# A change to a kernel

A Trainium2 kernel in raw Bass. Each change is traced through the code before it is run; then its result is given, and at the end why.

## The inputs

From the reference program:

~~~python
D_MODEL = 1024
BATCH = 1
SEQ = 256
DEPTH = 2
HEAD_DIM = 64
A_Q_HEADS = 8
A_KV_HEADS = 2
A_GROUP = A_Q_HEADS // A_KV_HEADS
WINDOW = 128
BLOCK = 128
ROPE_THETA = 500000.0
ROPE_DIM = HEAD_DIM // 4
A_WIDTH = A_Q_HEADS * HEAD_DIM
KV_WIDTH = A_KV_HEADS * HEAD_DIM
B_GROUPS = 8
B_GROUP_DIM = 64
B_WIDTH = B_GROUPS * B_GROUP_DIM
CHUNK = 128
EVEN_IN_WIDTH = A_WIDTH + 2 * KV_WIDTH + 2 * B_WIDTH
EVEN_MIX_WIDTH = A_WIDTH + B_WIDTH
POOL_WINDOWS = (2, 4, 8, 16)
POOL_GROUPS = len(POOL_WINDOWS)
POOL_WIDTH = D_MODEL
POOL_GROUP_DIM = POOL_WIDTH // POOL_GROUPS
MEM_LEN = 256
X_HEADS = 4
X_HEAD_DIM = D_MODEL // X_HEADS
N_EXPERTS = 16
N_EXPERT_GROUPS = 4
EXPERTS_PER_GROUP = N_EXPERTS // N_EXPERT_GROUPS
TOP_K = 2
D_EXPERT = D_MODEL // 2
ALPHA = (2.0 * DEPTH) ** 0.25
BETA = (8.0 * DEPTH) ** -0.25
LN_EPS = 1e-5
GRID_W = 64
CTX_LEN = 256
N_MIXERS = 3
Q_BLOCK = 128
ROPE_BASE = 10000.0
NORM_EPS = 1e-6
DIFF_DH = 64
DIFF_HEADS = D_MODEL // (2 * DIFF_DH)
def setup_inputs(seed=0):
    out = dict(first_inputs(seed))
    for name, value in second_inputs(seed + 1).items():
        if name != "x":
            out[name + "_2"] = value
    return out
def setup_inputs(seed=0):
    import zlib
    import numpy as np
    out = dict(_drawn_inputs(seed))
    spreads = {}
    factors = {'l0_sinks': 8.0,
     'l0_sgu_ln_b': 5.392,
     'ada_b_2': 3.25,
     'norm1_g_2': 8.0,
     'norm2_g_2': 6.848,
     'diff_q_norm_2': 8.0,
     'diff_k_norm_2': 8.0,
     'diff_lambda_q1_2': 64.0,
     'diff_lambda_k1_2': 64.0,
     'diff_lambda_q2_2': 8.0,
     'diff_lambda_k2_2': 8.0,
     'diff_subln_2': 8.0,
     'gqa_q_norm_2': 8.0,
     'gqa_k_norm_2': 8.0}
    for name, (base, spread) in spreads.items():
        noise = np.random.default_rng([zlib.crc32(name.encode()), seed]).standard_normal(out[name].shape)
        drawn = base * np.exp(spread * noise) if base else spread * noise
        out[name] = jnp.asarray(drawn.astype(out[name].dtype))
    for name, factor in factors.items():
        out[name] = (out[name] * factor).astype(out[name].dtype)
    return out
~~~

## The kernel

This version passes the check below. Parts that the changes do not touch are left out, as marked.

~~~python
from contextlib import ExitStack
import math
import numpy as np
import concourse.bass as bass
from concourse import mybir
F32 = mybir.dt.float32
F32R = mybir.dt.float32r
I32 = mybir.dt.int32
ACT = mybir.ActivationFunctionType
ALU = mybir.AluOpType
AXX = mybir.AxisListType.X
P = 128
TOK = 256
NT = TOK // P
D = 1024
KC = D // P
TILE = 2048
RAW, RING = 4, 4
# ... lines 19 to 35 left out
T_IOTA, T_FOLD = 384, 448
PAIR = dict(made=2, slots=2, gu=8, hidden=8, down=4, spread=2)
def gated_tiles(n_f):
    return n_f + n_f // 2
TOTAL = (2 * 24
         + 12 + 4 + gated_tiles(F_FFN // P) + 2
# ... lines 42 to 48 stand in the diff
MOE_AT = [N_MOD + 16 + gated_tiles(F_FFN // P) + 2 + 7 + 20]
MOE_AT.append(MOE_AT[0] + MOE_TILES + 5 + 20)
def by_vector(n):
    return n < N_MOD and n % 2 == 1 or any(0 <= n - at - 2 < MOE_TILES - 3 and n % 2 == at % 2 for at in MOE_AT)
def lo_count(n):
    mine = sum(by_vector(j) for j in range(n + 1))
    return (True, mine) if by_vector(n) else (False, n + 1 - mine)
class Count:
    STRIDE = dict(tile=LOOP_TILES, wb=8, gu=8)
# ... lines 58 to 61 left out
    def get(self, name):
        return self.n.get(name, 0)
    def add(self, name, k=1):
        self.n[name] = self.get(name) + k
    def at(self, name, offset=0):
# ... lines 67 to 70 left out
    def lo(self, n, moe):
# ... lines 72 to 76 left out
    def leave(self, iterations):
        self.i = None
        for name, stride in self.stride.items():
            gone = self.get(name) - self.entered.get(name, 0)
            assert gone in (0, stride), (name, gone)
# ... lines 82 to 85 left out
def build(nc, A, out):
    ctx = ExitStack()
    with ctx:
        def sb(name, shape, dt=F32):
            return ctx.enter_context(nc.sbuf_tensor(name, shape, dt))
        def sem(name):
            return ctx.enter_context(nc.semaphore(name))
        def dram(name, shape):
            return nc.dram_tensor(name, shape, F32, kind="Internal").ap()
        raw = sb("raw", [P, RAW, TILE])
        w_hi = sb("w_hi", [P, RING, TILE], F32R)
        w_lo = sb("w_lo", [P, RING, TILE], F32R)
        X = sb("X", [P, NT, D])
        at_hi = sb("at_hi", [P, KC, TOK], F32R)
        at_lo = sb("at_lo", [P, KC, TOK], F32R)
# ... lines 101 to 103 left out
        KT = sb("KT", [P, KC, 512])
        V = sb("V", [P, 4, D])
        QT = sb("QT", [P, KC, TOK])
        PB = sb("PB", [P, 4, 512])
        PT = sb("PT", [P, 2, 4, TOK])
        PRM = sb("PRM", [P, 2, D])
# ... lines 110 to 114 left out
        affA = sb("affA", [P, KC])
        bc = sb("bc", [P, B_COLS])
        rw = sb("rw", [P, KC, N_EXP])
        rw_hi = sb("rw_hi", [P, KC, N_EXP], F32R)
        rw_lo = sb("rw_lo", [P, KC, N_EXP], F32R)
        cond = sb("cond", [P, 2, KC])
        cond_hi = sb("cond_hi", [P, KC, 2], F32R)
        cond_lo = sb("cond_lo", [P, KC, 2], F32R)
# ... lines 123 to 133 left out
        PS = ctx.enter_context(nc.psum_tensor("PS", [P, 8, 512], F32))
        mods_d = dram("mods_d", (2, 12 * D))
        kd_d, vd_d = dram("kd_d", (P, KC, TOK)), dram("vd_d", (P, NT, D))
        kg_d, vg_d = dram("kg_d", (P, 2, TOK)), dram("vg_d", (P, NT, TOK))
        raw_landed = [sem(f"raw_landed{i}") for i in range(RAW)]
# ... lines 139 to 142 left out
        wb_full, wb_freed = sem("wb_full"), sem("wb_freed")
        y_freed = sem("y_freed")
# ... lines 145 to 171 left out
        out_done = sem("out_done")
        PBf = PB[:, :, :].rearrange("p a b -> p (a b)")
        KTf = KT[:, :, :].rearrange("p a b -> p (a b)")
        Vf = V[:, :, :].rearrange("p a b -> p (a b)")
        PTf = PT[:, :, :, :].rearrange("p a b c -> p (a b c)")
# ... lines 177 to 184 stand in the diff
        WT = QTf[:, 1024:2048].rearrange("p (g t) -> p g t", g=8)
        cbc = KTf.rearrange("p (e t) -> p e t", t=TOK)
        silu_buf = PBf[:, 0:512].rearrange("p (s t) -> p s t", s=2)
        he_buf = PBf[:, 512:1024].rearrange("p (s t) -> p s t", s=2)
        xe = [t[:, :, :].rearrange("p a (b s) -> p (a b) s", s=P) for t in (he_hi, he_lo)]
# ... lines 190 to 199 left out
        def gate_of(cnd, layer, part):
            lo = layer * 6 * D + part * D
            return mods_d[cnd:cnd + 1, lo:lo + D].rearrange("a d -> (a d)").partition_broadcast(P)
# ... lines 203 to 205 left out
        for part in (2, 5):
            prm_loads.append([(0, gate_of(1, 0, part))])
        prm_loads.append([(0, (A["l0_sgu_ln_g"], A["l0_sgu_ln_b"]))])
        for layer in (0, 1):
            for n in (1, 2, 3):
                prm_loads.append([(0, rowb(A[f"l{layer}_ln{n}_g"])), (1, rowb(A[f"l{layer}_ln{n}_b"]))])
        for layer in (0, 1):
            for part in (2, 5):
                prm_loads.append([(0, gate_of(0, layer, part))])
        ada = [A["ada_w_2"][i] for i in range(2)]
# ... lines 216 to 241 left out
        for layer, rows in enumerate(mod_rows):
            col0 = layer * 6 * D
            for buf, at, n in rows:
                loads.append((buf[0:2, at:at + n], bias[col0:col0 + n].partition_broadcast(2)))
                col0 += n
        assert len(loads) == N_COLIN + N_SETUP
        block = ctx.enter_context(nc.Block())
        @block.sync
        def _(sp):
            c = Count()
            def load(pieces, moe=False):
                n = c.get("tile")
                slot = n % RAW
                if n >= RAW:
                    vector, value = c.lo(n - RAW, moe)
                    sp.wait_ge(lo_done_v if vector else lo_done, value)
                for dst, src in pieces(raw[:, slot, :]):
                    sp.dma_start(dst, src).then_inc(raw_landed[slot], 16)
                c.add("tile")
            def cols512(w, n0):
                for h in range(2):
# ... lines 263 to 266 left out
                    load(pieces)
            def cols256(w, n0):
# ... lines 269 to 272 left out
                load(pieces)
            def gated(gate, up, down, n_f, moe=False):
                def gu(q, f):
                    def pieces(t):
                        v = t.rearrange("p (g k n) -> p g k n", g=2, n=P)
                        return [(v[:, g, :, :], w(q, f).rearrange("(k p) n -> p k n", p=P))
                                for g, w in enumerate((gate, up))]
                    load(pieces, moe)
                def dn(q, f):
# ... lines 282 to 284 left out
                    load(pieces, moe)
# ... lines 286 to 306 left out
            def moe(layer):
                g, u, dw = (A[f"l{layer}_e_{s}"] for s in ("gate", "up", "down"))
                nf = F_EXPERT // P
                def part(w):
                    return lambda q, f: w[q * 2 + f // nf, :, (f % nf) * P:(f % nf + 1) * P]
                def down(q, f):
                    return dw[q * 2 + f // nf, (f % nf) * P:(f % nf + 1) * P, :]
                assert c.get("tile") == MOE_AT[layer]
                gated(part(g), part(u), down, N_EXP * nf, True)
            def gemm(w, n0, n1):
                for n in range(n0, n1, 512):
                    cols512(w, n)
# ... lines 319 to 330 stand in the diff
            gemm(gqa_in, D, D + 512)
            for layer in range(2):
                if layer == 0:
                    gemm(A["l0_w_in"], 0, 1536)
                    cols256(A["l0_w_in"], 1536)
                else:
                    gemm(A["l1_w_in"], 0, D)
                    pw = A["l1_pool_w"].rearrange("g (c p) d -> p g c d", p=P)
                    load(lambda t: [(t.rearrange("p (g c d) -> p g c d", g=4, c=2)[:, :, j, :], pw[:, :, j, :])
                                    for j in range(2)])
                gemm(A[f"l{layer}_w_out"], 0, D)
                by256(A[f"l{layer}_xkv"], 0, D)
                gemm(A[f"l{layer}_xkv"], D, 2 * D)
                by256(A[f"l{layer}_xq"], 0, D)
                gemm(A[f"l{layer}_xo"], 0, D)
                moe(layer)
            gemm(diff_in, 0, 3 * D)
            gemm(diff_out, 0, D)
            ffn(0)
            gemm(gqa_in, 0, D + 512)
            gemm(gqa_out, 0, D)
            ffn(1)
            assert c.get("tile") == TOTAL
# ... lines 354 to 359 left out
        def _(pool):
            c = Count()
            def lo():
                n = c.get("tile")
                if not by_vector(n):
                    pool.wait_ge(hi_done, c.at("tile", 1))
                    nc.gpsimd.tensor_tensor(w_lo[:, n % RING, :], raw[:, n % RAW, :],
                                            w_hi[:, n % RING, :].bitcast(F32), ALU.subtract).then_inc(lo_done, 1)
                c.add("tile")
            def lo_until(end, head=0):
                for _ in range(head):
                    lo()
                loops = (end - c.get("tile")) // LOOP_TILES
                with pool.Fori(0, loops) as i:
                    c.enter(i)
                    for _ in range(LOOP_TILES):
                        lo()
                    c.leave(loops)
                while c.get("tile") < end:
                    lo()
            lo_until(N_MOD)
# ... lines 381 to 385 left out
        def _(pe):
            c = Count()
            def tile_wait(moe=False):
                vector, value = c.lo(c.get("tile"), moe)
# ... lines 390 to 395 left out
            def wb_wait():
                if c.get("wb") >= 4:
                    pe.wait_ge(wb_freed, c.at("wb", -3))
                bank = PS[:, 4 + c.get("wb") % 4, :]
                c.add("wb")
                return bank
            def y_wait(pairs=1):
                if c.get("y") + pairs > 2:
                    pe.wait_ge(y_freed, c.get("y") + pairs - 2)
                at = c.get("y")
                c.add("y", pairs)
                return at % 2
            def parts(dst, s_hi, s_lo, m_hi, m_lo, first, last):
                pe.matmul(dst, s_hi, m_hi, start=first, stop=False)
                pe.matmul(dst, s_hi, m_lo, start=False, stop=False)
                return pe.matmul(dst, s_lo, m_hi, start=False, stop=last)
            def at_wait():
                pe.wait_ge(wb_freed, c.at("wb"))
# ... lines 414 to 416 left out
            def to_at(src):
                for t in range(NT):
                    transpose_src()
                    for h in range(2):
                        bank = wb_wait()
# ... lines 422 to 426 left out
            def gemm(groups, width=512):
                for _ in range(groups):
                    pair = y_wait()
                    tiles = width * KC // TILE
                    for h in range(tiles):
                        hi, lo = tile_wait()
                        nk = KC // tiles
                        for kk in range(nk):
                            k = h * nk + kk
                            for t in range(NT):
                                ins = parts(PS[:, 2 * pair + t, 0:width],
                                            at_hi[:, k, t * P:(t + 1) * P], at_lo[:, k, t * P:(t + 1) * P],
                                            hi[:, kk * width:(kk + 1) * width], lo[:, kk * width:(kk + 1) * width],
                                            k == 0, k == KC - 1)
                        tile_end(ins)
            def gemm_t(tiles):
                for _ in range(tiles):
                    bank = wb_wait()
                    hi, lo = tile_wait()
                    for m in range(2):
                        for k in range(KC):
                            at = k * 256 + m * P
                            ins = parts(bank[:, m * TOK:(m + 1) * TOK], hi[:, at:at + P], lo[:, at:at + P],
                                        at_hi[:, k, :], at_lo[:, k, :], k == 0, k == KC - 1)
                    tile_end(ins)
            def gated(n_f, moe=False):
                pair = y_wait(2)
                def gu():
                    bank = wb_wait()
                    hi, lo = tile_wait(moe)
                    for g in range(2):
                        for k in range(KC):
                            at = (g * KC + k) * P
                            ins = parts(bank[:, g * TOK:(g + 1) * TOK], hi[:, at:at + P], lo[:, at:at + P],
                                        at_hi[:, k, :], at_lo[:, k, :], k == 0, k == KC - 1)
                    tile_end(ins)
                def dn(first, last):
                    c.add("gu", 2)
                    pe.wait_ge(he_ready, c.at("gu"))
                    hi, lo = tile_wait(moe)
                    f0 = (c.get("gu") - 2) % 4
                    for j in range(2):
                        for t in range(NT):
                            s_hi = he_hi[:, f0 + j, t * P:(t + 1) * P]
                            s_lo = he_lo[:, f0 + j, t * P:(t + 1) * P]
                            for n in range(2):
                                at = j * D + n * 512
                                ins = parts(PS[:, 2 * ((pair + n) % 2) + t, :], s_hi, s_lo, hi[:, at:at + 512],
                                            lo[:, at:at + 512], first and j == 0, last and j == 1)
# ... lines 476 to 479 left out
                def step(first=False):
                    gu()
                    gu()
                    dn(first, False)
# ... lines 484 to 492 left out
            def attention(n, s_groups, scores, n_chunks, pv):
                pe.wait_ge(y_freed, c.get("y"))
                pe.wait_ge(wb_freed, c.get("wb"))
                def transposed(i):
# ... lines 497 to 500 left out
                    bank = PS[:, 1 + 2 * (c.get("t") % 2), :]
# ... lines 502 to 507 left out
                base = c.get("t")
                for it in range(n + 3):
                    if it < n:
                        for g in range(s_groups):
                            bank = wb_wait()
# ... lines 513 to 515 left out
                    if 0 <= it - 3 < n:
                        pe.wait_ge(t_freed, base + it - 2)
                        pv(it - 3)
                pe.wait_ge(t_freed, c.get("t"))
            def o_bank():
                pair = y_wait()
                return PS[:, 2 * pair, :]
            def to_cols(srcs):
                for at in range(0, len(srcs), 4):
                    bank = wb_wait()
                    for j, s in enumerate(srcs[at:at + 4]):
                        ins = pe.transpose(bank[:, j * P:(j + 1) * P], s, ident[:, :])
                    ins.then_inc(wb_full, 1)
            pe.wait_ge(colin_landed, 16 * N_COLIN)
            bank = wb_wait()
            pe.transpose(bank[:, 0:C_ROWS], colin[0:C_ROWS, :], ident[0:C_ROWS, 0:C_ROWS]).then_inc(wb_full, 1)
            transpose_src()
            def mod_cols(layer):
# ... lines 534 to 547 stand in the diff
            def diff(path):
                nk = TOK * (1 + path)
                to_at(H)
                gemm(6)
                for t in range(NT):
                    transpose_src()
# ... lines 554 to 572 left out
                gemm(2)
                to_at(H)
                gated(F_FFN // P)
            def gqa_kv_cols(t, first):
                return [H[:, t, first + j * P:first + (j + 1) * P] for j in range(2)]
# ... lines 578 to 580 left out
            gemm(1)
# ... lines 582 to 584 left out
            def cross(layer):
                to_at(H)
                gemm_t(4)
                gemm(2)
# ... lines 589 to 608 left out
                pe.wait_ge(y_freed, c.get("y"))
                gemm(2)
            def moe(layer):
                to_at(X)
                bank = wb_wait()
                for k in range(KC):
                    ins = parts(bank[0:N_EXP, 0:TOK], rw_hi[:, k, :], rw_lo[:, k, :], at_hi[:, k, :], at_lo[:, k, :],
                                k == 0, k == KC - 1)
                ins.then_inc(wb_full, 1)
                transpose_src()
                bank = wb_wait()
# ... lines 620 to 624 left out
                bank = wb_wait()
                upto, ones = TAB[:, 256:384], TAB[:, 383:384].to_broadcast([P, P])
                for at, pairs in enumerate((((upto, 0),), ((ones, 0), (upto, 1)), ((ones, 0), (ones, 1)))):
                    for j, (w, t) in enumerate(pairs):
# ... lines 629 to 639 left out
            def experts_gathered(layer):
# ... lines 641 to 643 left out
                pair = y_wait(2)
                def y_bank(n, t):
                    return PS[:, 2 * ((pair + n) % 2) + t, :]
                def slots():
# ... lines 648 to 650 left out
                    for k in range(KC):
                        for t in range(NT):
                            ins = pe.matmul(PS[:, 6, k * SLOTS:(k + 1) * SLOTS], X[:, t, k * P:(k + 1) * P],
                                            onehot[:, p, t, 0:SLOTS], start=t == 0, stop=t == NT - 1)
                    ins.then_inc(g["x_full"], 1)
                    for t in range(NT):
                        pe.matmul(PS[:, 7, TOK:TOK + 1], onehot[:, p, t, :], rt[:, 10, t, 2 * p + 1:2 * p + 2],
                                  start=t == 0, stop=t == NT - 1)
                    for t in range(NT):
                        ins = pe.matmul(PS[:, 7, t * P:(t + 1) * P], onehot[:, p, t, :], ident[:, :], start=True, stop=True)
                    ins.then_inc(g["map_full"], 1)
                def gu():
                    n = q.get("gu")
                    hi, lo = tile_wait(True)
# ... lines 665 to 669 left out
                    for k in range(KC):
                        for w in (hi, lo):
                            ins = pe.matmul(PS[:, 4 + n % 2, 0:2 * P], xe[n // 4 % 2][:, k, :],
                                            w.rearrange("p (g k n) -> p g k n", g=2, n=P)[:, :, k, :],
                                            start=k == 0 and w is hi, stop=k == KC - 1 and w is lo)
                    tile_end(ins)
                    q.add("gu")
                def hidden():
# ... lines 678 to 680 left out
                    for j in range(2):
                        at = 2 * P + j * SLOTS
                        ins = pe.matmul(PS[:, 4 + n % 2, at:at + SLOTS], gu_rows[:, n % 2, j * P:(j + 1) * P],
                                        TAB[:, T_FOLD:T_FOLD + SLOTS], start=True, stop=True)
                    ins.then_inc(g["hidden_full"], 1)
                def down():
# ... lines 687 to 693 left out
                    hi, lo = tile_wait(True)
                    for j in range(2):
                        for m in range(2):
                            at = j * D + m * 512
                            for w in (hi, lo):
                                ins = pe.matmul(PS[:, 6 + m, :], hid[:, (2 * n + j) % 4, :], w[:, at:at + 512],
                                                start=n % 2 == 0 and j == 0 and w is hi,
                                                stop=n % 2 == 1 and j == 1 and w is lo)
                    tile_end(ins)
                def spread(last=False):
# ... lines 704 to 706 left out
                    for part in range(2):
                        for t in range(NT):
                            for m in range(2):
                                ins = pe.matmul(y_bank(m, t), slot_map[:, p, t * P:(t + 1) * P],
                                                o_parts[part][:, m * 512:(m + 1) * 512], start=False,
                                                stop=last and part == 1)
# ... lines 713 to 723 left out
                pe.wait_ge(wb_freed, c.get("wb"))
# ... lines 725 to 745 left out
                spread(last=True).then_inc(g["y_full"], 1)
                pe.sem_inc(wb_full, N_EXP // 2)
            def experts_dense():
                for e2 in range(N_EXP // 2):
                    bank = wb_wait()
# ... lines 751 to 757 left out
            for layer in range(2):
                to_at(X)
                if layer == 0:
# ... lines 761 to 787 left out
                    pe.wait_ge(y_freed, c.get("y"))
                    for t in range(NT):
                        transpose_src()
                        bank = wb_wait()
# ... lines 792 to 799 left out
                else:
# ... lines 801 to 803 left out
                    for j2 in range(4):
                        bank = wb_wait()
# ... lines 806 to 811 left out
                    hi, lo = tile_wait()
                    for g in range(4):
                        bank = wb_wait()
# ... lines 815 to 848 left out
            pe.wait_ge(y_freed, c.get("y"))
# ... lines 850 to 853 left out
        def _(act):
            c = Count()
            def split():
# ... lines 857 to 859 left out
                act.wait_ge(raw_landed[n % RAW], use if i is None else i * (32 * LOOP_TILES // RAW) + use)
# ... lines 861 to 863 left out
                nc.scalar.activation(w_hi[:, n % RING, :], raw[:, n % RAW, :], ACT.Copy).then_inc(hi_done, 1)
# ... lines 865 to 868 left out
            def tiles(n):
                for _ in range(n):
                    c.add("tile")
                    ahead()
# ... lines 873 to 876 left out
            def bank():
                b = PS[:, 4 + c.get("wb") % 4, :]
                c.add("wb")
                return b
# ... lines 881 to 929 left out
            def gated(n_f, moe):
                def gu():
# ... lines 932 to 941 left out
                    else:
                        act.wait_ge(wb_freed, c.at("wb"))
# ... lines 944 to 953 left out
                with act.Fori(0, loops) as i:
# ... lines 955 to 958 left out
                    assert c.get("split") - before[0] == LOOP_TILES
# ... lines 960 to 965 left out
            def attention(n, s_groups, nk, kind, scale, o_at=None, evac=None, chunks=None):
# ... lines 967 to 982 left out
                def copy_t(i):
# ... lines 984 to 986 left out
                    b = PS[:, 1 + 2 * ((c.get("t") - 1) % 2), :]
# ... lines 988 to 1005 left out
            def experts_gathered(layer):
# ... lines 1007 to 1009 left out
                def slots():
# ... lines 1011 to 1014 left out
                    nc.scalar.activation(xe[p][:, :, 0:SLOTS], PS[:, 6, :].rearrange("p (k s) -> p k s", k=KC), ACT.Copy)\
                        .then_inc(g["x_hi"], 1)
                    act.wait_ge(g["map_full"], q.at("slots"))
                    nc.scalar.activation(st[:, p, 0:1], PS[:, 7, TOK:TOK + 1], ACT.Copy)
                    nc.scalar.activation(slot_map[:, p, :], PS[:, 7, 0:TOK], ACT.Copy).then_inc(g["map_ready"], 1)
                def gu():
# ... lines 1021 to 1023 left out
                    nc.scalar.activation(gu_rows[:, n % 2, :], PS[:, 4 + n % 2, 0:2 * P], ACT.Copy).then_inc(g["gu_copied"], 1)
                    c.add("tile")
                    q.add("gu")
                def hidden():
# ... lines 1028 to 1030 left out
                    nc.scalar.activation(hid_silu[:, n % 2, :], PS[:, 4 + n % 2, 2 * P:2 * P + SLOTS], ACT.Silu)\
                        .then_inc(g["hidden_silu"], 1)
                def outputs():
# ... lines 1034 to 1036 left out
                    nc.scalar.activation(o_parts[0].rearrange("p (m n) -> p m n", m=2), PS[:, 6:8, :], ACT.Identity,
                                         scale=st[:, p, 0:1]).then_inc(g["o_hi"], 1)
                def step(m, first=False, last=False):
                    if m % 2 == 0 and not first:
# ... lines 1041 to 1043 left out
                    if m % 2 == 0 and not last:
# ... lines 1045 to 1054 left out
                step(0, first=True)
                steps, loops = steps_of(N_EXP * F_EXPERT // P)
                with act.Fori(0, loops) as i:
# ... lines 1058 to 1062 left out
                    assert c.get("split") - before == LOOP_TILES
# ... lines 1064 to 1066 left out
                for m in range(1 + 4 * loops, steps):
                    step(m, last=m == steps - 1)
# ... lines 1069 to 1073 left out
            def o_bank():
                b = PS[:, 2 * (c.get("y") % 2), :]
                c.add("y")
                return b
            def shifts(cnd, layer, norm):
                first = cnd * 48 + 24 * norm
                return modcol[:, layer, first:first + 8]
            def rms():
                for t in range(NT):
                    stat()
                    nc.scalar.activation(H[:, t, D:2 * D], X[:, t, :], ACT.Square, accum_out=ms[:, t:t + 1]).then_inc(act_step, 1)
                    c.add("own")
                    act.wait_ge(act_step, 1 + c.get("own"))
                    nc.scalar.activation(ms[:, 2 + t:3 + t], ms[:, t:t + 1], ACT.Sqrt, scale=1.0 / D, bias=ms[:, 4:5])\
                        .then_inc(stat_done, 1)
            for dst, src in loads[:N_COLIN]:
                act.dma_start(dst, src, allow_slow_non_contiguous=True).then_inc(colin_landed, 16)
            for _ in range(2):
                split()
            c.add("full")
            act.wait_ge(wb_full, 1)
            b = bank()
# ... lines 1096 to 1102 stand in the diff
                for buf, at, n in mod_rows[layer]:
                    act.dma_start(mods_d[:, col0:col0 + n], buf[0:2, at:at + n]).then_inc(mod_out, 16)
                    col0 += n
            def mod_from_dram(layer):
                act.wait_ge(mod_out, (32, 80)[layer])
                for cnd in range(2):
                    act.dma_start(mod_staged[layer][48 * cnd:48 * cnd + 48, :], mods_rows[layer, cnd]).then_inc(mod_in, 16)
            tiles(4)
            act.wait_ge(setup_landed, 16 * N_SETUP)
            hi_of(rw_hi[:, :, :], rw[:, :, :])
# ... lines 1113 to 1123 stand in the diff
                root(hs[:, 1, 0:NT * n])
            def diff(path):
                nk = TOK * (1 + path)
                if path:
                    act.dma_start(KT[:, :, 0:TOK], kd_d).then_inc(kv_in, 16)
# ... lines 1129 to 1136 left out
                for _ in range(4):
                    tiles(2)
                    heads(8)
                tiles(4)
# ... lines 1141 to 1154 left out
                tiles(4)
# ... lines 1156 to 1167 left out
            tiles(2)
# ... lines 1169 to 1183 left out
            for layer in range(2):
                to_at()
                if layer == 0:
# ... lines 1187 to 1190 left out
                    tiles(7)
# ... lines 1192 to 1206 left out
                else:
                    c.add("y", 2)
                    act.dma_start(V[:, 0:2, :], A["c_band"]).then_inc(tab_landed, 16)
                    tiles(4)
# ... lines 1211 to 1213 left out
                    tiles(1)
# ... lines 1215 to 1220 left out
                act.dma_start(H[:, :, 0:D], A["mem"][0].rearrange("(t p) d -> p t d", p=P)).then_inc(x_landed, 16)
                prm()
                c.add("y", 2)
                tiles(4)
                to_at()
                norm()
                c.add("wb", 4)
                c.add("y", 2)
                tiles(8)
                to_at()
                c.add("wb", 4)
                tiles(4)
# ... lines 1233 to 1236 left out
                tiles(4)
# ... lines 1238 to 1257 left out
                assert c.get("split") == split_to
# ... lines 1259 to 1268 left out
            for n in range(3):
                tiles(2)
# ... lines 1271 to 1275 left out
            tiles(4)
# ... lines 1277 to 1282 left out
        def _(dve):
# ... lines 1284 to 1288 left out
            def freed(ins):
                ins.then_inc(wb_freed, 1)
                dve.wait_ge(wb_freed, c.at("wb"))
            def y_done(ins):
                ins.then_inc(y_freed, 1)
                c.add("y")
                dve.wait_ge(y_freed, c.get("y"))
# ... lines 1296 to 1298 left out
            def bank():
                b = PS[:, 4 + c.get("wb") % 4, :]
                c.add("wb")
                return b
            def hi_wait():
                c.add("hi")
                dve.wait_ge(hi_evac, c.get("hi"))
# ... lines 1306 to 1310 left out
            def lo_tile(n):
                assert by_vector(n)
                value = n + 1
                dve.wait_ge(hi_done, value if c.i is None else c.i * LOOP_TILES + value)
                lo_of(w_lo[:, n % RING, :], raw[:, n % RAW, :], w_hi[:, n % RING, :]).then_inc(lo_done_v, 1)
# ... lines 1316 to 1328 left out
            def tiles(n):
                c.add("tile", n)
                dve.wait_ge(tile_used, c.get("tile"))
            def ybank(pair, t):
                return PS[:, 2 * (pair % 2) + t, :]
            def to_at(A8=None, B8=None):
# ... lines 1335 to 1355 left out
                def lo(j):
# ... lines 1357 to 1359 left out
                    lo_of(at_lo[sl], banks[j], at_hi[sl]).then_inc(wb_freed, 1)
                    dve.wait_ge(wb_freed, freed_before + j + 1)
# ... lines 1362 to 1389 left out
            def residual_add(per_pair):
                for p in range(2):
# ... lines 1392 to 1394 left out
                    for t in range(NT):
                        x = X[:, t, p * 512:(p + 1) * 512]
                        ins = dve.scalar_tensor_tensor(x, x, ALPHA, ybank(pair, t), ALU.mult, ALU.add)
                        if t == NT - 1:
                            ins.then_inc(y_freed, 1)
# ... lines 1400 to 1404 left out
            def residual_gate(per_pair, to_rms=True):
                prm_wait()
                order = [(p, t) for p in range(2) for t in range(NT)] if per_pair else [(p, t) for t in range(NT) for p in range(2)]
                first, gated_by, last_of_pair = c.get("y"), {}, {p: max(j for j, o in enumerate(order) if o[0] == p) for p in range(2)}
                seen = set()
                for j in range(len(order) + 1):
                    if j < len(order):
# ... lines 1412 to 1417 left out
                        if j == last_of_pair[p]:
                            ins.then_inc(y_freed, 1)
# ... lines 1420 to 1446 left out
            def affine_of(cnd, layer, norm):
                first = cnd * 48 + (0 if norm == 0 else 24)
# ... lines 1449 to 1452 left out
            def y_to(dsts, width=512, per=2):
                pair = c.get("y")
                tiles(per)
                for t in range(NT):
                    ins = dve.tensor_copy(dsts[t], ybank(pair, t)[:, 0:width])
                    if t == NT - 1:
                        ins.then_inc(y_freed, 1)
# ... lines 1460 to 1463 left out
            def settled():
                dve.wait_ge(dve_step, c.get("step"))
                dve.wait_ge(stat_ready, c.get("ask"))
                dve.wait_ge(y_freed, c.get("y"))
            def head_norm(n, dh, at, gain, signal=False, first=0, nt=NT):
                v = H[:, first:first + nt, at:at + n * dh].rearrange("p t (h d) -> p t h d", h=n)
# ... lines 1470 to 1494 left out
            def cols_out(dst):
# ... lines 1496 to 1498 left out
                freed(dve.tensor_copy(dst, b[:, 0:n * P].rearrange("p (k t) -> p k t", k=n)))
            def gated(n_f, moe):
                def gu(e):
# ... lines 1502 to 1508 left out
                    freed(dve.tensor_tensor(h, silu_buf[:, f % 2, :], b[:, TOK:2 * TOK], ALU.mult))
# ... lines 1510 to 1523 left out
                if moe:
                    lo_tile(c.get("tile") + 2)
# ... lines 1526 to 1539 left out
            def attention(n, s_groups, nk, kind, scale, o_at, o_evac):
                t0 = c.get("t")
                def m(i):
                    w = nk(i)
                    for g in range(s_groups):
# ... lines 1545 to 1547 left out
                        if kind == "sink":
# ... lines 1549 to 1552 left out
                            dve.scalar_tensor_tensor(p, b[:, 0:w], 0.125, TAB[:, 256 - w:256], ALU.mult, ALU.add)\
                                .then_inc(wb_freed, 1)
                            dve.wait_ge(wb_freed, c.get("wb"))
# ... lines 1556 to 1561 left out
                def norm(i):
# ... lines 1563 to 1565 left out
                    if kind == "diff":
                        s0, s1 = st[:, (2 * i) % 8, :], st[:, (2 * i + 1) % 8, :]
                        p0, p1 = PB[:, 2 * (i % 2), 0:w], PB[:, 2 * (i % 2) + 1, 0:w]
                        dve.reciprocal(s0[:, 3:4], s0[:, 1:2]).then_inc(wb_freed, 1)
                        dve.reciprocal(s1[:, 2:3], s1[:, 1:2]).then_inc(wb_freed, 1)
                        dve.wait_ge(wb_freed, c.get("wbn") + 2)
# ... lines 1572 to 1580 left out
                    else:
                        dve.reciprocal(s[:, 3:4], s[:, 1:2]).then_inc(wb_freed, 1)
                        c.add("wbn")
                        dve.wait_ge(wb_freed, c.get("wbn"))
                    dve.tensor_scalar(p, p, s[:, 3:4], None, ALU.mult).then_inc(p_ready, 1)
                c.n["wbn"] = c.get("wb")
# ... lines 1587 to 1604 left out
            freed(dve.tensor_copy(col[:, :], bank()[:, 0:C_ROWS]))
            hi_wait()
            ready(lo_of(cond_lo[:, :, :], cond[:, :, :].rearrange("p c k -> p k c"), cond_hi[:, :, :]))
            lo_tile(1)
            lo_tile(3)
            dve.wait_ge(setup_landed, 16 * N_SETUP)
            def mod_cols(layer):
                full()
                freed(dve.tensor_copy(modcol[:, layer, :], bank()[:, 0:96]))
                dve.wait_ge(wb_freed, c.get("wb"))
            def lambda_column():
                for j in range(2):
                    l0 = B_LAM + 128 * j
                    D1(dve.tensor_tensor(bc[:, l0:l0 + 64], bc[:, l0:l0 + 64], bc[:, l0 + 64:l0 + 128], ALU.mult))
                    D1(dve.tensor_reduce(lam[:, j:j + 1], bc[:, l0:l0 + 64], AXX, ALU.add))
                ask(dve.tensor_scalar(lam[:, 3:4], lam[:, 0:1], 1.0, None, ALU.mult))
                done()
# ... lines 1622 to 1635 stand in the diff
                    hi_wait()
                    D1(lo_of(rw_lo[:, :, :], rw[:, :, :], rw_hi[:, :, :]))
                if j == MOD_COLS_AT:
                    mod_cols(0)
            def diff(path):
# ... lines 1641 to 1663 left out
                dve.wait_ge(wb_freed, c.get("wb"))
# ... lines 1665 to 1672 left out
                dve.wait_ge(y_freed, c.get("y"))
                for t in range(NT):
                    head_norm(8, P, 0, B_SUB, signal=True, first=t, nt=1)
# ... lines 1676 to 1688 left out
            tiles(2)
            for t in range(NT):
                D1(dve.tensor_copy(H[:, t, 0:256], ybank(y_to_split, t)[:, 0:256]))
                ins = dve.tensor_copy(V[:, t, 0:256], ybank(y_to_split, t)[:, 256:512])
                if t == NT - 1:
                    ins.then_inc(y_freed, 1)
# ... lines 1695 to 1701 left out
            dve.wait_ge(wb_freed, c.get("wb"))
            dve.wait_ge(y_freed, c.get("y"))
            ask(dve.tensor_copy(hs[:, 0, 0:1], hs[:, 0, 0:1]))
            def cross(layer):
# ... lines 1706 to 1711 left out
                for j in range(4):
                    tiles(1)
                    freed(dve.tensor_copy(KT[:, 2 * j:2 * j + 2, 0:TOK], bank().rearrange("p (k t) -> p k t", k=2)))
# ... lines 1715 to 1717 left out
                for j in range(4):
                    tiles(1)
                    freed(dve.tensor_copy(QT[:, 2 * j:2 * j + 2, :], bank().rearrange("p (k t) -> p k t", k=2)))
# ... lines 1721 to 1737 left out
            def router():
                full()
                freed(dve.tensor_copy(PBf[0:N_EXP, 0:TOK], bank()[0:N_EXP, 0:TOK]))
# ... lines 1741 to 1748 left out
                freed(dve.tensor_tensor(R(1), b, small(0).to_broadcast([P, NT, N_EXP]), ALU.subtract))
                dve.wait_ge(wb_freed, c.get("wb"))
# ... lines 1751 to 1775 left out
                freed(dve.tensor_reduce(rt[:, 0, 0, 0:1], b[:, NT * N_EXP:(NT + 1) * N_EXP], AXX, ALU.max))
                dve.wait_ge(wb_freed, c.get("wb"))
# ... lines 1778 to 1865 left out
            def experts_dense():
# ... lines 1867 to 1869 left out
                dve.wait_ge(wb_freed, c.get("wb"))
# ... lines 1871 to 1884 left out
            for layer in range(2):
# ... lines 1886 to 1890 left out
                if layer == 0:
# ... lines 1892 to 1932 left out
                    dve.wait_ge(wb_freed, c.get("wb"))
# ... lines 1934 to 1955 left out
                    for t in range(NT):
# ... lines 1957 to 1960 left out
                        dve.wait_ge(wb_freed, c.get("wb"))
# ... lines 1962 to 2004 left out
            for t in range(NT):
                D1(dve.tensor_copy(H[:, t, D:D + 256], ybank(pair, t)[:, 0:256]))
                ins = dve.tensor_copy(V[:, 2 + t, 0:256], ybank(pair, t)[:, 256:512])
                if t == NT - 1:
                    ins.then_inc(y_freed, 1)
# ... lines 2010 to 2019 left out
            dve.wait_ge(wb_freed, c.get("wb"))
# ... lines 2021 to 2079 left out
~~~

## The check

Each version is built for the chip and then run in the instruction-level simulator with its race detector on. The run must end, and the outputs must be finite and agree with the reference within bounds. A version can fail by a data race, a semaphore race, a deadlock, NaN or inf, wrong values, a read of memory that it has not written, or a refusal by the build. The simulator fills memory that was never written with NaN and refuses most reads of bytes that still belong to an earlier tile. The race detector takes semaphore waits and drains, with what follows from them, as order. Queue order serves between TensorE's matmuls and transposes, except in the row-tile case below; on another engine it does not order a compute instruction's write after an earlier compute instruction's read, whatever the distance. It also counts as data races, when nothing orders them, two engines on one PSUM bank and 32-partition quadrant, reads included; two matmuls from different row tiles of one tiling mode into one bank and quadrant; and two Pool instructions in which different Q7 cores both read or both write the same 16 partitions, the cores being counted from each operand's start partition. A wait on an engine's compute instruction covers its earlier compute instructions. Most reads of SBUF or PSUM bytes last written under another tensor's name are refused, padding included.

## Change 1, to the kernel above

~~~diff
--- before.py
+++ after.py
@@ -42,7 +42,8 @@
          + 7 + 5 + 2 * (4 + 8 + 4 + 4 + gated_tiles(N_EXP * F_EXPERT // P))
          + 12 + 4 + gated_tiles(F_FFN // P)
          + 6 + 4 + gated_tiles(F_FFN // P))
-MOD_COLS_AT = 20
+MOD_PARTS = 6
+MOD_COLS_AT = 4
 N_MOD = 48
 MOE_TILES = gated_tiles(N_EXP * F_EXPERT // P)
 LAYER_TILES = 4 + 4 + 4 + 4 + 4 + MOE_TILES
@@ -177,8 +178,9 @@
         PRMf = PRM[:, :, :].rearrange("p a b -> p (a b)")
         rtf = rt[:, :, :, :].rearrange("p a b c -> p (a b c)")
         mod_rows = [[(KTf, 0, 4096), (Vf, 0, 2048)], [(Vf, 2048, 2048), (PTf, 0, 2048), (PRMf, 0, 2048)]]
-        mod_groups = [buf[0:2, at + g * 512:at + (g + 1) * 512] for layer in mod_rows for buf, at, n in layer
-                      for g in range(n // 512)]
+        mod_parts = [buf[0:2, at + g * TILE:at + (g + 1) * TILE] for layer in mod_rows for buf, at, n in layer
+                     for g in range(n // TILE)]
+        assert len(mod_parts) == MOD_PARTS
         mod_staged = [QT[0:96, 0, 0:P], rtf[0:96, 0:P]]
         QTf = QT[:, :, :].rearrange("p a b -> p (a b)")
         sgu_raw = KTf[:, 2048:3072].rearrange("p (g s) -> p g s", g=8)
@@ -319,12 +321,18 @@
             def by256(w, n0, n1):
                 for n in range(n0, n1, 256):
                     cols256(w, n)
-            gemm(ada[0], 0, RAW * 256)
+            def modulation(layer, part, first, last):
+                for k in range(first, last):
+                    load(lambda t: [(t[64 * j:64 * j + 64, :],
+                                     ada[layer][k * P + 64 * j:k * P + 64 * j + 64, part * TILE:(part + 1) * TILE])
+                                    for j in range(2)])
+            modulation(0, 0, 0, RAW)
             for dst, src in loads[N_COLIN:]:
                 sp.dma_start(dst, src, allow_slow_non_contiguous=True).then_inc(setup_landed, 16)
             sp.dma_start(X[:, :, :], A["ctx_2"][0].rearrange("(t p) d -> p t d", p=P)).then_inc(x_landed, 16)
-            gemm(ada[0], RAW * 256, 6 * D)
-            gemm(ada[1], 0, 6 * D)
+            modulation(0, 0, RAW, KC)
+            for part in range(1, MOD_PARTS):
+                modulation(part // 3, part % 3, 0, KC)
             gemm(diff_in, 0, 3 * D)
             gemm(diff_out, 0, D)
             ffn(0)
@@ -534,14 +542,19 @@
                 pe.wait_ge(mod_in, 32 * (layer + 1))
                 bank = wb_wait()
                 pe.transpose(bank[:, 0:96], mod_staged[layer], ident[0:96, 0:96]).then_inc(wb_full, 1)
-            for j in range(len(mod_groups)):
-                bank = wb_wait()
-                for h in range(2):
+            for j in range(MOD_PARTS):
+                if j % 2:
+                    y_wait(2)
+                    base = 0
+                else:
+                    pe.wait_ge(wb_freed, c.get("wb"))
+                    c.add("wb", 4)
+                    base = 4
+                for k in range(KC):
                     hi, lo = tile_wait()
-                    for kk in range(4):
-                        k = 4 * h + kk
-                        ins = parts(bank[0:2, :], cond_hi[:, k, :], cond_lo[:, k, :], hi[:, kk * 512:(kk + 1) * 512],
-                                    lo[:, kk * 512:(kk + 1) * 512], k == 0, k == KC - 1)
+                    for n in range(4):
+                        ins = parts(PS[0:2, base + n, :], cond_hi[:, k, :], cond_lo[:, k, :], hi[:, n * 512:(n + 1) * 512],
+                                    lo[:, n * 512:(n + 1) * 512], k == 0, k == KC - 1)
                     tile_end(ins)
                 if j == MOD_COLS_AT:
                     mod_cols(0)
@@ -1096,7 +1109,8 @@
             nc.scalar.activation(cond[:, :, :], b[:, 0:16].rearrange("p (c k) -> p c k", c=2), ACT.Silu).then_inc(act_step, 1)
             act.wait_ge(act_step, 1)
             hi_of(cond_hi[:, :, :], cond[:, :, :].rearrange("p c k -> p k c"))
-            c.add("wb", 24)
+            c.add("wb", 4 * (MOD_PARTS // 2))
+            c.add("y", 2 * (MOD_PARTS // 2))
             def mod_to_dram(layer):
                 stat()
                 col0 = layer * 6 * D
@@ -1113,11 +1127,11 @@
             tiles(N_MOD // 2 - 4)
             mod_to_dram(0)
             mod_from_dram(0)
-            tiles(4)
+            tiles(KC)
             rms()
             stat()
             nc.scalar.activation(lam[:, 0:2], lam[:, 0:2], ACT.Exp).then_inc(stat_done, 1)
-            tiles(N_MOD // 2 - 4)
+            tiles(N_MOD // 2 - KC)
             mod_to_dram(1)
             plain(1)
             def heads(n):
@@ -1622,14 +1636,24 @@
                 D1(dve.tensor_tensor(lam[:, 2:3], lam[:, 1:2], lam[:, 0:1], ALU.subtract))
                 D1(dve.tensor_scalar(lam[:, 2:3], lam[:, 2:3], -LAMBDA_INIT, None, ALU.add))
                 D1(dve.tensor_scalar(bc[:, B_SUB:B_SUB + 128], bc[:, B_SUB:B_SUB + 128], 1.0 - LAMBDA_INIT, None, ALU.mult))
-            for j, group in enumerate(mod_groups):
-                if 0 < j < len(mod_groups) - 1:
-                    lo_tile(2 * j + 3)
-                tiles(2)
-                freed(dve.tensor_tensor(group, group, bank()[0:2, :], ALU.add))
-                if j % 12 == 11:
+            for j, part in enumerate(mod_parts):
+                for k in range(0, KC, 2):
+                    n = j * KC + k
+                    if 0 < n < N_MOD - 2:
+                        lo_tile(n + 3)
+                    tiles(2)
+                rows = part.rearrange("p (b n) -> p b n", b=4)
+                if j % 2:
+                    dve.tensor_tensor(rows, rows, PS[0:2, 0:4, :], ALU.add).then_inc(y_freed, 2)
+                    c.add("y", 2)
+                    dve.wait_ge(y_freed, c.get("y"))
+                else:
+                    dve.tensor_tensor(rows, rows, PS[0:2, 4:8, :], ALU.add).then_inc(wb_freed, 4)
+                    c.add("wb", 4)
+                    dve.wait_ge(wb_freed, c.get("wb"))
+                if j % 3 == 2:
                     ask(dve.tensor_copy(hs[:, 0, 0:1], hs[:, 0, 0:1]))
-                if j == 13:
+                if j == 3:
                     dve.wait_ge(x_landed, 16)
                     rms_to_h()
                     lambda_column()
~~~

### Trace

1. Hunks in order.
   - Constants: MOD_PARTS = 6, MOD_COLS_AT 20 → 4.
   - Views: `mod_groups` (24 of 512 columns) become `mod_parts` (6 of 2048) over KTf, Vf, PTf and PRMf.
   - SP: each modulation tile is now one k-chunk of 128 rows × 2048 columns, loaded as two 64-partition DMAs into `raw`.
   - PE: even parts use banks 4-7 under `wb`, odd parts banks 0-3 under `y`. There are eight tiles per part.
   - ACT: `wb` +12 instead of +24, `y` +6, and tiles(8)/tiles(16) around `rms`.
   - DVE: one add per part over four banks, then `y_freed` +2 or `wb_freed` +4. The ask comes at j = 2 and 5, the rms work at j = 3.

2. Tile totals. 6 × KC = 48 = N_MOD. SP issues modulation(0,0,0,4), modulation(0,0,4,8), then parts 1 to 5: 4 + 4 + 40 = 48. `part // 3, part % 3` gives (0,1), (0,2), (1,0), (1,1), (1,2), and 3 × 2048 = 6144 = 6·D. Later tile numbers stay put, so `MOE_AT` and `TOTAL` hold. Each load has two pieces of 16, that is 32 per tile, which agrees with `32 * LOOP_TILES // RAW` in `split`. The two pieces cover partitions 0-63 and 64-127, so the whole slot is written. The lambda is consumed inside `load`, so `k` is current.

3. Are the values right? The tile for k holds rows kP+p at partition p. The stationary operand is `cond_hi[:, k, :]`, taken from `p c k -> p k c`, the same k chunk the old code formed as `4 * h + kk`. Moving slice n covers columns n·512 of the part, written to bank base+n. DVE's `rows` splits the part as b = 4 by n = 512 and adds banks base..base+3, so column order is kept. `mod_parts` is KTf[0:2048], KTf[2048:4096], Vf[0:2048], Vf[2048:4096], PTf[0:2048], PRMf[0:2048]. These are the ranges the biases were loaded into, and DVE has already waited `setup_landed`.

4. Four accumulation groups are open at once. Each sits in its own bank, with start only at k == 0. The Trainium skill's PSUM page limits what `first_mm` clears to one bank and the written quadrants, so bank base+1's start leaves base+0's bits alone. Each output is 512 fp32, one full bank.

5. `wb` by hand.
   - PE enters the loop with wb = 1.
   - Part 0 waits wb_freed ≥ 1 and wb becomes 5. Part 2 waits ≥ 5 and wb becomes 9. Part 4 waits ≥ 9 and wb becomes 13.
   - DVE frees 1 for the first transpose, then reaches 5, 9 and 13.
   - mod_cols(0) after part 4: `wb_wait` with 13 takes bank 4 + 13%4 = 5 and waits ≥ 10. Part 2's release leaves 9 and part 4's gives 13, so bank 5 is taken only after DVE has read part 4.
   - DVE's `bank()` also has wb = 13, bank 5, then `freed` to 14. The old count there was 22 or so at a different j, but after the phase it was 26 and is now 14, both 2 mod 4.

6. Bank 4 at part 0. The first transpose sits in bank 4, and ACT reads it for `cond` as well as DVE for `col`. Previously bank 4 was next written at the fourth group; now it is written by the first matmul. Does wb_freed ≥ 1 cover ACT's read? That count is DVE's alone. However, PE passes `transpose_src()` beforehand, and DVE's `ready(lo_of(cond_lo...))` comes after `hi_wait()`. ACT issues `hi_of(cond_hi...)` after `act.wait_ge(act_step, 1)`, which follows its PSUM read. The body of `transpose_src` is left out, but cond_lo must be ready before any matmul in either version, and that chain closes the read.

7. `y` by hand. `y_wait(2)` at part 1: 0 + 2 > 2 is false, so no wait; banks 0-3 have had no earlier user. Part 3 waits y_freed ≥ 2, part 5 waits ≥ 4. DVE releases 2, 4, 6. The next gemm has c.y = 6: it waits ≥ 5, met only at 6, pair 0. Parity is even, as before. ACT adds 6 and DVE adds 6, so `ybank(pair, t)` agrees on every engine.

8. Does DVE read finished sums? Before the add, `tiles(2)` four times brings the wait to tile_used ≥ 8(j+1). The tile's increment rides the last matmul, n = 3 of k = 7. Matmuls complete in order by the skill's TensorE page, so all four banks are done. Meanwhile PE writes the other half of PSUM, so no bank is shared.

9. DVE low-part schedule. The old calls were lo_tile(2j+3) for j 1..22, tiles 5..47. The new guard 0 < n < 46 with n even gives n = 2..44, again 5..47 in the same relation to `tiles`. Tiles 1 and 3 come before the loop. At n = 22, lo_tile(25) needs hi_done 26 with ACT at 24 tiles. At n = 30, lo_tile(33) needs 34 with ACT at 32. The old j = 13 needed 30 with ACT at 28. The lead of two is unchanged, so the left-out `ahead` faces the same demand.

10. Handshake with ACT. ACT: tiles(4), rw_hi, tiles(20) → 24, then `mod_to_dram(0)` waits the ask at j = 2, issued after 24 tiles and part 2's add. Next tiles(8) → 32 and `rms()`, matched by DVE's j = 3. The Exp ask comes from `lambda_column`. Then tiles(16) → 48 and `mod_to_dram(1)`, matched by j = 5. Order of asks is kept on both sides. `hi_wait()` for rw_hi at j = 3 follows ACT's early `hi_of`.

11. Can PE block this? While DVE is in rms work at j = 3, PE in part 4 needs wb_freed ≥ 9, given at j = 2, and ACT's last split asks only for earlier tiles. At mod_cols(0), mod_in ≥ 32 comes from ACT DMAs issued at tile 24. DVE needs PE's tile 40, then frees part 4, then waits `full()` for the transpose. No cycle appears. `modcol` is still filled before the modulation ends.

12. Operand legality. The DVE add has one PSUM input [2,4,512] across four banks, with SBUF input and output of equal shape, all starting at partition 0. The advanced-details page allows one instruction over several PSUM banks, and the kernel's ACT already reads `PS[:, 6:8, :]`. In-place add is element-aligned. Completion increments of 2 and 4 on a VectorE instruction are less settled: the skill's overview says compute semaphores increment by 1, and `pe.sem_inc(wb_full, N_EXP // 2)` is a separate instruction. As counts they are sound, since every waiter tolerates the jump. Whether the builder takes them is the one open point.

13. Weighing. Counts, banks, parity and asks agree on all engines. The riskiest new access is mod_cols(0)'s transpose into bank 5 just after part 4, closed by wb_freed ≥ 10, reachable only at 13. The remaining doubt is a refusal of the larger increments. The forecast is a pass.

Verdict before the run: it passes the check (chance of passing: 86 in 100).

### Result

The version passed the check. It also gave the right result on a Trainium2 chip.

## Why change 1 passed

A near version deadlocked:

~~~text
DeadlockException: Deadlock detected!
simulate(): machine quiescent with 51 timeline(s) still parked — deadlock:
  core 0 I-13455: parked on SemWait { wait: SyncWait { sync_type: semaphore, id: 117, ant_name: Some("stat_ready"), wait_mode: sem_ge_imm, wait_value: Some(2), wait_reg: None }, receive_overhead_ns: 8 }
  core 0 I-16089: parked on SemWait { wait: SyncWait { sync_type: semaphore, id: 104, ant_name: Some("hi_done"), wait_mode: sem_ge_imm, wait_value: Some(34), wait_reg: None }, receive_overhead_ns: 7 }
[cut]
~~~

From that version to this one:

~~~diff
--- before.py
+++ after.py
@@ -1128,9 +1128,9 @@
             mod_to_dram(0)
             mod_from_dram(0)
-            tiles(4)
+            tiles(KC)
             rms()
             stat()
             nc.scalar.activation(lam[:, 0:2], lam[:, 0:2], ACT.Exp).then_inc(stat_done, 1)
-            tiles(N_MOD // 2 - 4)
+            tiles(N_MOD // 2 - KC)
             mod_to_dram(1)
             plain(1)
~~~

The likeliest break was the order between ACT's `tiles` counts and DVE's handshake at `j == 3`. DVE calls `rms_to_h()` only after part 3's four rounds, n = 24, 26, 28, 30. The last calls `lo_tile(33)`, which waits for hi_done 34. `tiles(24)` plus `tiles(KC)` puts ACT at 32 tiles before `rms()`, so its splits have run far enough.

With `tiles(4)`, ACT entered `rms()` at 28 tiles. The message shows stat_ready awaited at 2, likely the first `stat()` in `rms()`, since `mod_to_dram(0)` takes the first ask. It also shows hi_done awaited at 34, which is DVE's: tile 33 is odd. DVE had already passed `lo_tile(31)`, so hi_done had reached 32 but not 34. ACT waited for DVE's ask, and DVE for ACT's split, for ever. `tiles(N_MOD // 2 - KC)` then keeps the total at 48.

The deciding rule comes from the code: each engine runs its stream in order, so the tiles ACT splits before `rms()` must cover what DVE consumes before its matching ask. The message confirms it. Banks 0-3 and 4-7 alternate under `y_freed` and `wb_freed`, which keeps PE's writes off the sums DVE is reading.

The trace in hindsight. Steps 9 and 10 decided it: 34 needed with ACT at 32, against 30 with ACT at 28 in the old code, and the asks matched at j = 2, 3 and 5. Recounting gives the same values, including bank 5 and wb_freed ≥ 10 in step 5 and y_freed ≥ 5 in step 7. Step 6 rests partly on the left-out `transpose_src` body, and step 9 on the left-out `ahead`. The near run shows that 28 tiles fall short of 34. The pass settles step 12's doubt for builder and simulator: `then_inc(y_freed, 2)` and `then_inc(wb_freed, 4)` are accepted. The separate correct chip run shows that they worked there in this kernel.

To carry over. When a change regroups tiles so that one engine reaches a handshake later, recount how many tiles every partner has processed before its side of it, and compare that with the highest tile the first engine awaits beforehand.
